# A change to a kernel

A Trainium2 kernel in raw Bass. Each change is traced through the code before it is run; then its result is given, and at the end why.

## The inputs

From the reference program:

~~~python
D_MODEL = 1024
BATCH = 1
SEQ = 1024
DEPTH = 1
CHUNK = 64
Q_BLOCK = 128
HEAD_DIM = D_MODEL // 16
NEG_INF = -1e30
H_A = 4
H_IDX = 4
D_IDX = HEAD_DIM // 2
TOPK_MAX = 256
H_B = 4
CONV_K = 4
H_C = 4
N_PREV_CHUNKS = 8
MAX_REL_PAST = 128
N_REL = CHUNK + MAX_REL_PAST
H_D = 4
DQ_D = HEAD_DIM // 2
W_A = H_A * HEAD_DIM
W_B = H_B * HEAD_DIM
W_C = H_C * HEAD_DIM
W_D = H_D * 2 * DQ_D
W_BRANCH = W_A
N_BRANCH = 4
COL_SIZES = (W_A, W_A, W_A, H_IDX * D_IDX, D_IDX, H_IDX,
             W_B, W_B, W_B, H_B, H_B, W_B,
             W_C, W_C, W_C,
             W_D, W_D, W_D)
C_IN = sum(COL_SIZES)
N_GROUPS = 4
EXPERTS_PER_GROUP = 8
N_EXPERTS = N_GROUPS * EXPERTS_PER_GROUP
TOP_K_INNER = 2
F_EXPERT = D_MODEL // 2
MOE_BLOCK = 128
kernel_name = 'hybrid_gated_dsa_mlstm_band_diffattn_hmoe'
_drawn_inputs = setup_inputs
def setup_inputs(seed: int = 0) -> dict:
    key = jax.random.key(seed)
    ks = jax.random.split(key, 24)
    f32 = jnp.float32
    nl = DEPTH
    def nrm(k, shape, scale):
        return jax.random.normal(k, shape, f32) * scale
    return {
        'x': nrm(ks[0], (BATCH, SEQ, D_MODEL), 1.0),
        'norm_mix_g': 1.0 + nrm(ks[1], (nl, D_MODEL), 0.01),
        'w_in': nrm(ks[2], (nl, D_MODEL, C_IN), D_MODEL ** -0.5),
        'conv_w': nrm(ks[3], (nl, CONV_K, 2 * W_B), CONV_K ** -0.5),
        'conv_b': nrm(ks[4], (nl, 2 * W_B), 0.01),
        'mlstm_i_bias': nrm(ks[5], (nl, H_B), 0.1),
        'mlstm_f_bias': jnp.linspace(3.0, 6.0, H_B, dtype=f32)[None, :] + nrm(ks[6], (nl, H_B), 0.1),
        'mlstm_norm_g': 1.0 + nrm(ks[7], (nl, W_B), 0.01),
        'relpos_bias': nrm(ks[8], (nl, H_C, N_REL), 0.1),
        'diff_lambda': nrm(ks[9], (nl, 4, DQ_D), 0.1),
        'diff_norm_g': 1.0 + nrm(ks[10], (nl, W_D), 0.01),
        'w_branch': nrm(ks[11], (nl, N_BRANCH, W_BRANCH, D_MODEL), W_BRANCH ** -0.5),
        'w_gate': nrm(ks[12], (nl, D_MODEL, N_BRANCH * D_MODEL), D_MODEL ** -0.5),
        'w_out': nrm(ks[13], (nl, D_MODEL, D_MODEL), (N_BRANCH * D_MODEL) ** -0.5),
        'norm_ffn_g': 1.0 + nrm(ks[14], (nl, D_MODEL), 0.01),
        'router_group_w': nrm(ks[15], (nl, D_MODEL, N_GROUPS), D_MODEL ** -0.5),
        'router_group_b': nrm(ks[16], (nl, N_GROUPS), 0.01),
        'router_expert_w': nrm(ks[17], (nl, D_MODEL, N_EXPERTS), D_MODEL ** -0.5),
        'router_expert_b': nrm(ks[18], (nl, N_EXPERTS), 0.01),
        'expert_w1': nrm(ks[19], (nl, N_EXPERTS, D_MODEL, F_EXPERT), D_MODEL ** -0.5),
        'expert_w3': nrm(ks[20], (nl, N_EXPERTS, D_MODEL, F_EXPERT), D_MODEL ** -0.5),
        'expert_w2': nrm(ks[21], (nl, N_EXPERTS, F_EXPERT, D_MODEL), F_EXPERT ** -0.5),
        'final_norm_g': 1.0 + nrm(ks[22], (D_MODEL,), 0.01),
    }
def setup_inputs(seed=0):
    import zlib
    import numpy as np
    out = dict(_drawn_inputs(seed))
    spreads = {}
    factors = {'norm_mix_g': 2.824,
     'conv_b': 27.349,
     'mlstm_i_bias': 64.0,
     'mlstm_norm_g': 45.869,
     'relpos_bias': 8.0,
     'diff_lambda': 4.0,
     'diff_norm_g': 27.688,
     'router_group_b': 31.801,
     'router_expert_b': 11.526,
     'final_norm_g': 31.862,
     'norm_ffn_g': 5.579}
    for name, (base, spread) in spreads.items():
        noise = np.random.default_rng([zlib.crc32(name.encode()), seed]).standard_normal(out[name].shape)
        drawn = base * np.exp(spread * noise) if base else spread * noise
        out[name] = jnp.asarray(drawn.astype(out[name].dtype))
    for name, factor in factors.items():
        out[name] = (out[name] * factor).astype(out[name].dtype)
    return out
~~~

## The kernel

This version passes the check below. Parts that the changes do not touch are left out, as marked.

~~~python
from contextlib import ExitStack
from functools import partial
import concourse.bass as bass
from concourse import mybir
F32 = mybir.dt.float32
F32R = mybir.dt.float32r
I32 = mybir.dt.int32
U32 = mybir.dt.uint32
ALU = mybir.AluOpType
ACT = mybir.ActivationFunctionType
AX = mybir.AxisListType
P = 128
SEQ = 1024
DM = 1024
NT = SEQ // P
KC = DM // P
CH = 64
HD = 64
NH = 4
W = NH * HD
DI = 32
# ... lines 22 to 28 left out
NG, EG, NE = 4, 8, 32
FE = 512
FT = FE // P
CAP = 96
# ... lines 33 to 39 stand in the diff
NGT = 4 * KC
# ... lines 41 to 53 left out
def chained(eng, chain):
    sem, count = chain
    def link(ins):
        count[0] += 1
        ins.then_inc(sem, 1)
        eng.wait_ge(sem, count[0])
    return link
def build(nc, a):
    ctx = ExitStack()
    with ctx:
        first = 16512
        ctx.enter_context(nc.sbuf_tensor("sbuf_room", [P, 207 * 256], F32))
        def sb(name, shape, at_kb, dt=F32):
            return nc.alloc_sbuf_tensor_at(name, shape, dt, offset=first + int(at_kb * KB))
        early = []
        def sem(name):
            return nc.alloc_semaphore(name=name)
# ... lines 71 to 73 left out
        def dram(name, shape, dt=F32):
            return nc.dram_tensor(name, shape, dt, kind="Internal").ap()
        s = Shared()
        s.sb, s.sem, s.dram = sb, sem, dram
        s.dve_chain, s.act_chain, s.pool_chain = ((sem(n), [0]) for n in ("dve_chain", "act_chain", "pool_chain"))
        s.psum = ctx.enter_context(nc.psum_tensor("psum", [P, 8, 512], F32))
# ... lines 80 to 128 left out
        s.shifted = dram("shifted", [P, NH, 768])
        s.negm_rows = dram("negm_rows", [NT, NH, P])
# ... lines 131 to 137 stand in the diff
        s.wb = [sb(f"wbr{i}", [P, 4, 2, P], 192 + 4 * i) for i in range(2)]
        s.wb_lo = [sb(f"wb_lo{i}", [P, 4, 2, P], 192 + 4 * i, F32R) for i in range(2)]
        s.wb_hi = [sb(f"wb_hi{i}", [P, 4, 2, P], (200, 172)[i], F32R) for i in range(2)]
        s.sem = early_sem
        project(nc, a, s)
        attend(nc, a, s)
        s.sem = late_sem = s.spare = sem
# ... lines 145 to 150 left out
            return nc.alloc_semaphore(name=name, num=numbers.pop(0))
# ... lines 152 to 161 stand in the diff
        s.ov_f = sb("ov_f", [1, 2, N_OV], 202.5)
        s.ov_i = sb("ov_i", [1, 2, N_OV], 202.75, I32)
# ... lines 164 to 170 left out
        s.a_high, s.a_low, s.a_used = sem("a_high"), sem("a_low"), sem("a_used")
# ... lines 172 to 175 left out
        def load_a(eng, e, j, q, done=None):
            eng.dma_start(s.wa[j][q][:, :, :, :], a["expert_up"][bass.ds(e, 1), q].rearrange("o p c m n -> (o p) c m n")
                          ).then_inc(s.wa_in[j][q] if done is None else done, 16)
        def load_b(eng, e, j, q, done=None):
# ... lines 180 to 182 left out
        s.sem = fresh_sem
        mix(nc, a, s)
        routing = route(nc, a, s)
        s.sem = late_sem
# ... lines 187 to 215 left out
    sb, sem, psum = s.sb, s.sem, s.psum
# ... lines 217 to 226 left out
    rows = [sb(f"rows{i}", [NH, SEQ], 64 + 4 * i) for i in range(4)]
# ... lines 228 to 258 left out
    squared = s.squared
# ... lines 260 to 890 left out
def attend(nc, a, s):
    sb, sem, psum = s.sb, s.sem, s.psum
# ... lines 893 to 897 left out
    zeros = sb("zeros", [CAP, DM], 191.25)
# ... lines 899 to 920 left out
    zeros_ready, zeros_stored, gate_taken = sem("zeros_ready"), sem("zeros_stored"), sem("gate_taken")
# ... lines 922 to 940 left out
    def before(u, of):
        mine = set(of(u))
        return max((v for v in range(u) if mine & set(of(v))), default=None)
# ... lines 944 to 961 left out
    BURST = 3 * KC
# ... lines 963 to 985 left out
    with nc.Block() as block:
        @block.sync
        def _(sp):
            def bring(kind, done):
# ... lines 990 to 993 left out
                dst = s.v1 if kind == "C" else s.v2
# ... lines 995 to 1000 left out
            for k in range(2 * NGT):
# ... lines 1002 to 1005 left out
# ... lines 1006 to 1015 stand in the diff
                for n, at in ((0, 12), (1, 41)):
                    if k == at:
# ... lines 1018 to 1022 left out
                if k == 54:
                    sp.wait_ge(out_normed, 2 * NT)
# ... lines 1025 to 1031 stand in the diff
            for k in range(2):
# ... lines 1033 to 1047 left out
        def _(act):
# ... lines 1049 to 1054 left out
            at, m = [0], [0]
            def copy_group():
# ... lines 1057 to 1059 left out
                if isinstance(what, str):
                    c, t0 = g0 % 2, g0 // 2 * 4
                    dst = k_of[what][:, c, t0 * P:(t0 + 4) * P]
                else:
                    dst = pt[m[0] % 4][:, 0:ng * P]
# ... lines 1065 to 1079 left out
            def scale(u):
# ... lines 1081 to 1431 left out
def mix(nc, a, s):
    sb, sem, psum = s.sb, s.sem, s.psum
# ... lines 1434 to 1438 left out
    NG_IN = 5
    gate = [sb(f"gate{i}", [P, SEQ], (160, 164, 168, 176, 180)[i]) for i in range(NG_IN)]
# ... lines 1441 to 1465 left out
    steps = [(d, m) for d in range(KC) for m in range(4)]
# ... lines 1467 to 1610 left out
def route(nc, a, s):
    sb, sem, psum = s.sb, s.sem, s.psum
# ... lines 1613 to 1616 left out
    ssq, rms = sb("ssq2", [P, NT], 201.5), sb("rms2", [P, NT], 201.5625)
    eps = sb("eps4", [P, 1], 201.625)
    hot_m, hot_c = sb("hot_m", [P, 2, NT, NE], 204.75, F32R), sb("hot_c", [P, 2, NT, CAP], 184, F32R)
# ... lines 1620 to 1632 left out
    hot = sb("r_hot", [P, 2, NT, NE], 178)
# ... lines 1634 to 1639 left out
    zeros = sb("zero_row", [P, DM // P], 177.9375)
# ... lines 1641 to 1643 left out
    out_ready, x2_ready, summed, rooted = sem("out_ready"), sem("x2_ready"), sem("summed4"), sem("rooted")
# ... lines 1645 to 1684 left out
        link = chained(pool, s.pool_chain)
# ... lines 1686 to 1691 left out
        exact = dict(allow_small_or_imprecise_dtypes=True)
# ... lines 1693 to 1716 left out
        late = s.late
# ... lines 1718 to 1756 left out
    def vector(dve):
        link = chained(dve, s.dve_chain)
# ... lines 1759 to 1908 left out
        link(nc.vector.tensor_reduce(out=v[:, 2, :], in_=g_e[:, :, :], axis=AX.X, op=ALU.add))
# ... lines 1910 to 1912 left out
        link(nc.vector.tensor_tensor(s.gates[:, 0, :], v[:, 7, :], v[:, 2, :], ALU.mult))
        link(nc.vector.tensor_tensor(s.gates[:, 1, :], s.gates[:, 0, :], v[:, 6, :], ALU.mult))
# ... lines 1915 to 1920 stand in the diff
            nc.tensor.matmul(at, triu[:, :], both[:, t0:t1, :].rearrange("p t e -> p (t e)"), start=True, stop=False)
            nc.tensor.matmul(at, ones[:, :], cum[:, t0:t1, :].rearrange("p t e -> p (t e)"), start=False,
# ... lines 1923 to 1964 left out
        def first_rows(rows, hots, stop=False, turn=False):
# ... lines 1966 to 2020 left out
        first_rows(h2[(EARLY + 1) % 2], oh_late[1][:, :], stop=True).then_inc(s.x_turned, 1)
# ... lines 2022 to 2025 left out
        def late_tokens():
# ... lines 2027 to 2032 stand in the diff
# ... lines 2033 to 2039 left out
    act_, hid = sb("gl", [CAP, FE], 192), sb("hid", [CAP, FE], 194)
    yo = [sb(f"yo{i}", [CAP, DM], 88 + 4 * i) for i in range(2)]
    idx = [sb(f"idx{i}", [CAP, 1], 200.5 + 0.0625 * i, I32) for i in range(2)]
    MORE = (SEQ - 1) // CAP
    late, asg = s.late, s.asg
    many = sb("l_many", [P, NE, MORE], 197)
    hot2, picked2 = sb("l_hot", [P, 2 * NT, NE], 198.25), sb("l_picked", [P, 2 * NT, NE], 204.75)
    cnt = sb("l_cnt", [P, 3, NE], 201)
# ... lines 2048 to 2053 stand in the diff
    idx_set, idx_seen = sem("idx_set"), sem("idx_seen")
    xT_ready, xT_high, xT_low = sem("xT_ready5"), sem("xT_high"), sem("xT_low")
    s.x_turned, s.rows_set = xT_ready, sem("rows_set")
    a_high, a_low, a_used = s.a_high, s.a_low, s.a_used
    b_high, b_low, b_used = sem("b_high"), sem("b_low"), sem("b_used")
    glu_ready, glu_half, hid_ready = sem("glu_ready"), sem("glu_half"), sem("hid_ready")
# ... lines 2060 to 2066 stand in the diff
    Y_END = 0
    hT_of = {False: (hT_hi, hT_lo), True: (xT_hi[0], xT_lo[0])}
    w_first = sb("w_first", [P, 2048], 88, F32R)
    def hi_a(i, j, q):
        at = w_hi[(6 * j + q) % 4]
        if isinstance(i, int) and (i, j) == (0, 0):
            at = s.w0_hi[q]
        elif isinstance(i, int) and (i, j, q) == (0, 1, 0):
            at = w_first
# ... lines 2076 to 2098 left out
    def y_banks(end=False):
        at = Y_END if end else Y
        return psum[0:CAP, at:at + 2, :]
# ... lines 2102 to 2108 left out
    def x_low_first(dve, r):
        dve.wait_ge(xT_high if r else s.x_half["high"], 1)
        nc.vector.tensor_tensor(half_of(xT_lo[0], r), psum[:, r, 0:4 * CAP], half_of(xT_hi[0], r).bitcast(F32),
                                ALU.subtract).then_inc(xT_low if r else s.x_half["low"], 1)
    s.x_low_first = x_low_first
    def loop(eng, body):
        for j in range(2):
            body(0, j, j == 0, False)
        with eng.Fori(1, NE // 2 - 1) as i:
            for j in range(2):
# ... lines 2119 to 2125 stand in the diff
            if before is not None:
# ... lines 2127 to 2134 stand in the diff
                for q in range(4):
                    sp.wait_ge(a_used, i * 8 + (4 * j - 8 + q + 1))
                    s.load_a(sp, i * 2 + j, j, q)
            if down:
                for q in range(2):
                    sp.wait_ge(b_used, i * 4 + (2 * j - 6 + q + 1))
                    s.load_b(sp, i * 2 + (j - 1), 1 - j, q)
        refill(1, 1, True, True)
        with sp.Fori(2, NE // 2) as i:
# ... lines 2144 to 2152 stand in the diff
            for q in range(4):
                s.load_a(sp, e, 0, q, ov["weights"])
# ... lines 2155 to 2157 left out
    def gpsimd(pool):
        def rows(j, done):
# ... lines 2160 to 2162 left out
        def body(i, j, start, last):
# ... lines 2164 to 2167 left out
            pool.tensor_copy(idx[j][:, :], s.tok_of[:, bass.ds(i * 2 + j, 1)]).then_inc(idx_set, 1)
            pool.wait_ge(idx_set, i * 2 + (j - 1))
# ... lines 2170 to 2179 stand in the diff
            pool.sem_inc(idx_seen, 1)
# ... lines 2181 to 2189 stand in the diff
            w_h = hi_a(i, j, q)
# ... lines 2191 to 2228 left out
        def body(i, j, start, last):
# ... lines 2230 to 2238 left out
            up(i, j, 1)
# ... lines 2240 to 2245 stand in the diff
            if not start:
# ... lines 2247 to 2253 left out
            if last:
# ... lines 2255 to 2260 stand in the diff
            pe.wait_ge(over_ready, 1)
            for q in range(2 * NT):
                ins = nc.tensor.matmul(psum[0:CAP, OVER, 0:N_OV + 1], over_c[:, q, :], over_b[:, q, :],
                                       start=(q == 0), stop=(q == 2 * NT - 1))
            ins.then_inc(over_used, 1)
        def body(b):
            pe.wait_ge(ov["rows"], b * 16 + 16)
            x_transposes(0).then_inc(ov["xT"], 1)
# ... lines 2269 to 2285 left out
    def scalar(act):
# ... lines 2287 to 2294 left out
        def high_b(i, j, q, used, end=False):
# ... lines 2296 to 2298 left out
            dst = hi_end(q) if end else hi_b(j, q)
            nc.scalar.activation(dst.rearrange("p f n -> p (f n)"),
                                 wb[j][q][:, :, :].rearrange("p f n -> p (f n)"), ACT.Copy).then_inc(b_high, 1)
        def x_high(i, j, first):
            act.wait_ge(xT_ready, i * 2 + (j + 1))
# ... lines 2304 to 2323 stand in the diff
            early = isinstance(i, int) and i == 0
            late = isinstance(i, int) and i == NE // 2 - 1
            if start:
# ... lines 2327 to 2330 left out
                nc.scalar.activation(half_of(xT_hi[0], 1), psum[:, 1, 0:4 * CAP], ACT.Copy).then_inc(xT_high, 1)
# ... lines 2332 to 2352 left out
            if not (start or last):
# ... lines 2354 to 2360 stand in the diff
            if late:
                for q in range(2):
                    high_b(i, 1, q, (a_used, i * 8 + 4), True)
            else:
# ... lines 2365 to 2374 stand in the diff
            act.wait_ge(ov["up"], b + 1)
            nc.scalar.activation(act_[:, :], psum[0:CAP, UP, :], ACT.Sigmoid).then_inc(ov["glu"], 1)
            act.wait_ge(ov["hT"], b + 1)
            nc.scalar.activation(h_flat(hT_ov), h_bank(), ACT.Copy).then_inc(ov["hT_taken"], 1)
            act.wait_ge(ov["y"], b + 1)
# ... lines 2380 to 2387 stand in the diff
            nc.vector.tensor_tensor(act_[:, :], psum[0:CAP, at, :], act_[:, :], ALU.mult).then_inc(half, 1)
            dve.wait_ge(half, value)
            return nc.vector.tensor_tensor(hid[:, :], psum[0:CAP, at + 1, :], act_[:, :], ALU.mult)
        def low_a(i, j, q):
            dve.wait_ge(a_high, i * 8 + (4 * j + q + 1))
            nc.vector.tensor_tensor(wa_lo[j][q][:, :, :, :].rearrange("p c m n -> p (c m n)"),
                                    wa[j][q][:, :, :, :].rearrange("p c m n -> p (c m n)"),
                                    hi_a(i, j, q).rearrange("p c m n -> p (c m n)").bitcast(F32),
                                    ALU.subtract).then_inc(a_low, 1)
        def low_b(i, j, q, end=False):
            dve.wait_ge(b_high, i * 4 + (2 * j + q + 1))
            high = hi_end(q) if end else hi_b(j, q)
            nc.vector.tensor_tensor(wb_lo[j][q][:, :, :].rearrange("p f n -> p (f n)"),
                                    wb[j][q][:, :, :].rearrange("p f n -> p (f n)"),
                                    high.rearrange("p f n -> p (f n)").bitcast(F32),
                                    ALU.subtract).then_inc(b_low, 1)
# ... lines 2404 to 2410 stand in the diff
            link(nc.vector.tensor_reduce(out=cnt[:, 0, :], in_=many[:, :, :], axis=AX.X, op=ALU.add))
            link(nc.vector.memset(cnt[:, 1, :], 1.0))
# ... lines 2413 to 2435 stand in the diff
            dve.wait_ge(glu_ready, i * 2 + (j + 1))
# ... lines 2437 to 2445 left out
            dve.wait_ge(hT_high, i * 2 + (j + 1))
# ... lines 2447 to 2454 stand in the diff
                low_b(i, 1, 0, True)
            else:
# ... lines 2457 to 2481 stand in the diff
            wide = [P, 2 * NT, N_OV + 1]
            nc.vector.tensor_tensor(over_b[:, :, :],
                                    late["b"][:, NE:NE + N_OV + 1].unsqueeze(1).to_broadcast(wide),
                                    line(5).unsqueeze(2).to_broadcast(wide), ALU.is_equal).then_inc(over_hot, 1)
            dve.wait_ge(over_hot, 1)
            for k in range(2):
                mine = slice(k * NT, (k + 1) * NT)
                ins = nc.vector.tensor_tensor(over_b[:, mine, :], over_b[:, mine, :].bitcast(F32),
                                              late["tok"][:, :].unsqueeze(2).to_broadcast([P, NT, N_OV + 1]),
                                              ALU.mult)
            ins.then_inc(over_ready, 1)
            dve.wait_ge(over_used, 1)
            nc.vector.tensor_copy(s.tok_of[:, NE:NE + N_OV], psum[0:CAP, OVER, 0:N_OV]).then_inc(over_tok, 1)
# ... lines 2495 to 2531 stand in the diff
            act.wait_ge(summed, t + 1)
            if t:
                act.wait_ge(rooted, t)
            nc.scalar.activation(junk[:, :], s.x2[t][:, :], ACT.Square,
                                 accum_out=ssq[:, t:t + 1]).then_inc(squared, 1)
            act.wait_ge(squared, NT + t + 1)
            nc.scalar.activation(rms[:, t:t + 1], ssq[:, t:t + 1], ACT.Sqrt, bias=eps[:, 0:1],
                                 scale=1.0 / DM).then_inc(rooted, 1)
# ... lines 2540 to 2561 stand in the diff
    w = i["w_in"][0].reshape(KC, P, -1)
    sizes = dict(qa=256, ka=256, va=256, qi=128, ki=32, wi=4, qb=256, kb=256, vb=256, ib=4, fb=4, ob=256,
                 qc=256, kc=256, vc=256, qd=256, kd=256, vd=256)
    col, at = {}, 0
    for n, z in sizes.items():
        col[n] = w[:, :, at:at + z]
# ... lines 2568 to 2571 left out
    out = {
# ... lines 2573 to 2588 left out
        "expert_up": np.stack([i[n][0].reshape(NE, 4, 2, P, FE) for n in ("expert_w1", "expert_w3")],
                              axis=4).transpose(0, 1, 3, 2, 4, 5),
# ... lines 2591 to 2610 left out
~~~

## The check

Each version is built for the chip and then run in the instruction-level simulator with its race detector on. The run must end, and the outputs must be finite and agree with the reference within bounds. A version can fail by a data race, a semaphore race, a deadlock, NaN or inf, wrong values, a read of memory that it has not written, or a refusal by the build. The simulator fills memory that was never written with NaN and refuses most reads of bytes that still belong to an earlier tile.

## Change 1, to the kernel above

~~~diff
--- before.py
+++ after.py
@@ -33,7 +33,9 @@
 N_OV = (2 * SEQ - NE) // CAP
 EARLY = 6
 ZERO_ROW = EARLY * P
-SLOTS = (NE + N_OV) * CAP
+LATE = 2
+NO_ROW = (NE - LATE) * CAP
+NO_ROW_OV = N_OV * CAP
 KB = 1024
 T_QI, T_KI, T_QB, T_KB, T_QC, T_KC, T_QA, T_KA, T_QD, T_KD = 0, 1, 2, 4, 6, 8, 10, 12, 14, 16
 NTT = 18
@@ -131,7 +133,7 @@
         s.spill = dram("spill", [2, P, 6 * SEQ])
         s.yT_back = dram("yT_back", [2, P, 2, SEQ])
         s.gate_pre = dram("gate_pre", [NGT, P, SEQ])
-        s.ys = dram("ys", [SLOTS, DM])
+        s.ys, s.ys_ov = dram("ys", [NO_ROW + 1, DM]), dram("ys_ov", [NO_ROW_OV + 1, DM])
         s.y_stored = [sem(f"y_stored{i}") for i in range(2)]
         s.x_in = [sem(f"x_in{i}") for i in range(NT)]
         s.squared = sem("squared")
@@ -152,10 +154,15 @@
         s.x2 = [sb(f"x2_{t}", [P, DM], 32 + 4 * t) for t in range(NT)]
         s.gates = sb("gates", [P, 2, NT], 202)
         s.row_of = sb("row_of", [P, 2 * NT], 202.125, I32)
+        s.ov_row = sb("ov_row", [P, 2 * NT], 206.75, I32)
+        s.slot_gate = sb("slot_gate", [CAP, NE], 200.25)
         s.tok_of = sb("tok_of", [CAP, NE + N_OV], 202.25, I32)
         s.totals = sb("totals", [P, NE], 203)
         s.asg = sb("asg", [P, 8, 2, NT], 203.125)
         s.late_ready, s.routed = sem("late_ready"), sem("routed")
+        s.gates_set, s.gates_summed = sem("gates_set"), sem("gates_summed")
+        s.rows_in = [sem(f"rows_in{t}") for t in range(NT)]
+        s.summed = sem("x2_summed")
         s.late = {n: sb("late_" + n, shape, at) for n, shape, at in (
             ("e", [P, NE], 196), ("steps", [P, (SEQ - 1) // CAP], 196.125), ("b", [P, NE + N_OV + 1], 196.25),
             ("c", [P, CAP], 196.5), ("tok", [P, NT], 196.875))}
@@ -1006,10 +1013,13 @@
                 sp.dma_start(s.gate_pre[k // 2, :, (k % 2) * 512:(k % 2 + 1) * 512], gate_out[k % 2][:, :]
                              ).then_inc(gate_stored[k % 2], 16)
                 if k in range(16, 30, 2):
-                    at = NE + (k - 16) // 2 * N_OV // 7
+                    at = (k - 16) // 2 * N_OV // 7
                     sp.wait_ge(zeros_ready, 1)
-                    sp.dma_start(s.ys[at * CAP:(at + N_OV // 7) * CAP, :].rearrange("(b p) n -> p b n", p=CAP),
+                    sp.dma_start(s.ys_ov[at * CAP:(at + N_OV // 7) * CAP, :].rearrange("(b p) n -> p b n", p=CAP),
                                  zeros[:, :].unsqueeze(1).to_broadcast([CAP, N_OV // 7, DM])).then_inc(zeros_stored, 16)
+                if k == 30:
+                    for rows, at in ((s.ys, NO_ROW), (s.ys_ov, NO_ROW_OV)):
+                        sp.dma_start(rows[at:at + 1, :], zeros[0:1, :]).then_inc(zeros_stored, 16)
                 if k == 9:
                     sp.dma_start(bias[:, :, :], bass.AP(s.shifted.tensor, P - 1,
                                                         [[NH * 768 - 1, P], [768, NH], [1, BAND]])).then_inc(bias_in, 16)
@@ -1025,7 +1035,7 @@
                     for n in range(2):
                         sp.dma_start(yT_again[n][:, :, :], s.yT_back[n]).then_inc(mix_in, 16)
                 if k == 56:
-                    sp.wait_ge(zeros_stored, 16 * 7)
+                    sp.wait_ge(zeros_stored, 16 * 9)
                     sp.wait_ge(y_ready, 2)
                     for d in range(2):
                         sp.dma_start(s.wb[d][:, :, :, :], a["w_branch"][d]).then_inc(mix_in, 16)
@@ -1915,6 +1925,10 @@
         numbers(EARLY, NT)
         dve.wait_ge(counted, 1)
         nc.vector.tensor_copy(s.totals[:, :], psum[:, 4, 0:NE]).then_inc(s.routed, 1)
+        for k in range(2):
+            ins = nc.vector.tensor_tensor(hot[:, k, :, :], hot[:, k, :, :],
+                                          s.gates[:, k, :].unsqueeze(2).to_broadcast([P, NT, NE]), ALU.mult)
+        ins.then_inc(s.gates_set, 1)
     def tensor(pe):
         def positions(t0, t1):
             at = psum[:, 7, t0 * NE:t1 * NE]
@@ -2027,6 +2041,14 @@
             pe.wait_ge(hot_ready, 2)
             tokens(EARLY, NT).then_inc(hot_used, 1)
         s.late_tokens = late_tokens
+        def slot_gates():
+            pe.wait_ge(s.gates_set, 1)
+            for k in range(2):
+                for t in range(NT):
+                    ins = nc.tensor.matmul(psum[0:CAP, 3, 0:NE], hot_c[:, k, t, :].bitcast(F32), hot[:, k, t, :],
+                                           start=(k == 0 and t == 0), stop=(k == 1 and t == NT - 1))
+            ins.then_inc(s.gates_summed, 1)
+        s.slot_gates = slot_gates
     return Engines(sync=sync, gpsimd=gpsimd, scalar=scalar, vector=vector, tensor=tensor)
 def experts(nc, a, s):
     sb, sem, psum = s.sb, s.sem, s.psum
@@ -2048,6 +2070,17 @@
     cmpj = sb("l_cmpj", [1, N_OV, NE], 197)
     over_b, over_c = sb("over_b", [P, 2 * NT, N_OV + 1], 0, F32R), sb("over_c", [P, 2 * NT, CAP], 4, F32R)
     OVER = 3
+    gate_slots, iota_set = sem("gate_slots"), sem("iota_set")
+    late_hot, late_low, late_ready = sem("late_hot"), sem("late_low"), sem("late_sums")
+    hotT = [sb(f"hotT{k}", [CAP, SEQ], 112 + 4 * k, F32R) for k in range(LATE)]
+    tok_iota = sb("tok_iota", [CAP, SEQ], 120)
+    tok_f = sb("tok_f", [CAP, LATE], 206.8125)
+    yl_hi = [sb(f"yl_hi{k}", [CAP, DM], 88 + 4 * k, F32R) for k in range(LATE)]
+    yl_lo = [sb(f"yl_lo{k}", [CAP, DM], 160 + 4 * k, F32R) for k in range(LATE)]
+    ov_rows = [sb(f"ov_rows{k}", [P, DM], 128 + 4 * k) for k in range(2)]
+    ov_in, ov_added, ov_listed = [sem(f"ov_in{k}") for k in range(2)], sem("ov_added"), sem("ov_listed")
+    def late_banks(t):
+        return (2, 4, 6, 0)[t % 4]
     ov_set, over_ready, over_used, over_tok = sem("ov_set"), sem("over_ready"), sem("over_used"), sem("over_tok")
     over_hot, ov_table = sem("over_hot"), sem("ov_table")
     table = sb("act_table", [P, 1], 203.875)
@@ -2060,7 +2093,7 @@
     hT_ready, hT_high, hT_low, y_taken = sem("hT_ready"), sem("hT_high"), sem("hT_low"), sem("y_taken")
     y_stored, y_half = s.y_stored, sem("y_half")
     ov = {n: sem("ov_" + n) for n in ("go", "idx", "rows", "weights", "xT", "xT_taken", "up", "glu", "half",
-                                      "hid", "hT", "hT_taken", "y", "y_taken", "stored")}
+                                      "hid", "hT", "hT_taken", "y", "y_taken", "stored", "chain")}
     UP, Y = 4, 6
     def up_bank(i, j):
         return Y if isinstance(i, int) and (i, j) == (0, 0) else UP
@@ -2119,7 +2152,7 @@
                 body(i, j, False, False)
         for j in range(2):
             body(NE // 2 - 1, j, False, j == 1)
-    def overflow(eng, body, before=None):
+    def overflow(eng, body, before=None, then=None):
         eng.wait_ge(ov_set, 1)
         blocks = eng.value_load(s.ov_i[0:1, 1, 0:1], min_val=0, max_val=N_OV)
         with eng.If(blocks > 0):
@@ -2127,8 +2160,15 @@
                 before()
             with eng.Fori(0, N_OV) as b:
                 body(b)
+            if then is not None:
+                then()
     def expert_of(eng, b):
         return eng.value_load(s.ov_i[0:1, 0, bass.ds(b, 1)], min_val=0, max_val=NE - 1)
+    s.fg, s.fg_in = sb("fg", [P, DM], 68), sem("fg_in")
+    def load_final_gain(sp):
+        sp.wait_ge(s.x_turned, NE)
+        sp.dma_start(s.fg[:, :], a["g_final"].partition_broadcast(P)).then_inc(s.fg_in, 16)
+    s.load_final_gain = load_final_gain
     def sync(sp):
         def refill(i, j, up, down):
             if up:
@@ -2144,9 +2184,11 @@
             for j in range(2):
                 refill(i, j, True, True)
         refill(NE // 2, 0, False, True)
+        s.load_final_gain(sp)
         def before():
             sp.wait_ge(ov_table, 1)
             sp.wait_ge(b_used, 2 * NE)
+            sp.wait_ge(late_ready, NT)
         def body(b):
             sp.wait_ge(ov["go"], b + 1)
             e = expert_of(sp, b)
@@ -2170,10 +2212,35 @@
             pool.sem_inc(idx_seen, 1)
             rows(j, xg_in[j])
         loop(pool, body)
+        exact = dict(allow_small_or_imprecise_dtypes=True)
+        pool.wait_ge(a_used, 4 * (NE - 1))
+        pool.iota(tok_iota[:, 0:ZERO_ROW], pattern=[[1, ZERO_ROW]], base=0, channel_multiplier=0, **exact)
+        pool.iota(tok_iota[:, ZERO_ROW:], pattern=[[1, SEQ - ZERO_ROW]], base=ZERO_ROW + 1, channel_multiplier=0,
+                  **exact).then_inc(iota_set, 1)
+        pool.wait_ge(s.rows_set, 1)
+        for j in range(2):
+            pool.wait_ge(y_stored[j], 16 * (NE // 2 - 1))
+        for k in range(2):
+            for t in range(NT):
+                if k:
+                    pool.wait_ge(s.rows_in[t], 16)
+                col = k * NT + t
+                pool.indirect_dma_start(s.x2[t][:, :], None, s.ys,
+                                        bass.IndirectOffsetOnAxis(ap=s.row_of[:, col:col + 1].bitcast(U32), axis=0),
+                                        compute_op=ALU.add).then_inc(s.rows_in[t], 16)
         def before():
             pool.wait_ge(over_tok, 1)
             pool.wait_ge(b_used, 2 * NE)
             pool.sem_inc(ov["go"], 1)
+        def then():
+            pool.wait_ge(ov_listed, 1)
+            for n in range(2 * NT):
+                if n >= 2:
+                    pool.wait_ge(ov_added, n - 1)
+                col = n % 2 * NT + n // 2
+                pool.indirect_dma_start(ov_rows[n % 2][:, :], None, s.ys_ov,
+                                        bass.IndirectOffsetOnAxis(ap=s.ov_row[:, col:col + 1].bitcast(U32), axis=0)
+                                        ).then_inc(ov_in[n % 2], 16)
         def body(b):
             pool.tensor_copy(idx[0][:, :], s.tok_of[:, bass.ds(b + NE, 1)]).then_inc(ov["idx"], 1)
             pool.wait_ge(ov["idx"], b + 1)
@@ -2181,9 +2248,7 @@
             rows(0, ov["rows"])
             pool.wait_ge(ov["stored"], b * 16 + 16)
             pool.sem_inc(ov["go"], 1)
-        overflow(pool, body, before)
-        for j in range(2):
-            pool.wait_ge(y_stored[j], 16 * (NE // 2 + j))
+        overflow(pool, body, before, then)
     def tensor(pe):
         def up(i, j, q):
             pe.wait_ge(a_low, i * 8 + (4 * j + q + 1))
@@ -2240,6 +2305,7 @@
             if start:
                 pe.wait_ge(xT_low, 1)
                 up(i, j, 2)
+                s.slot_gates()
             if not last:
                 pe.wait_ge(xg_in[1 - j], i * 16 + (16 + 16 * j))
                 x_transposes(1 - j).then_inc(xT_ready, 1)
@@ -2255,6 +2321,26 @@
                 down(i, 0, False, (1,))
         loop(pe, body)
         down(NE // 2 - 1, 1, False, end=True)
+        def late(t, k):
+            for h in range(2):
+                if t == 0:
+                    pe.wait_ge(late_low, k + 1 + k * h)
+                for r, y in enumerate((yl_hi[k], yl_lo[k])):
+                    ins = nc.tensor.matmul(psum[:, late_banks(t) + h, :], hotT[k][:, t * P:(t + 1) * P],
+                                           y[:, h * 512:(h + 1) * 512], start=(k == 0 and r == 0),
+                                           stop=(k == LATE - 1 and r == 1))
+            if k == LATE - 1:
+                ins.then_inc(late_ready, 1)
+        pe.wait_ge(late_hot, LATE)
+        late(0, 0)
+        late(1, 0)
+        late(0, 1)
+        late(1, 1)
+        for t in range(2, NT):
+            if t >= 4:
+                pe.wait_ge(s.summed, t - 3)
+            for k in range(LATE):
+                late(t, k)
         def before():
             pe.wait_ge(y_taken, NE - 1)
             pe.wait_ge(y_half, 2)
@@ -2304,20 +2390,26 @@
             if not first:
                 act.wait_ge(a_used, i * 8 + (4 * j - 4))
             nc.scalar.activation(x_flat(xT_hi[j]), x_banks(), ACT.Copy).then_inc(xT_high, 1)
-        def y_end(i):
-            act.wait_ge(y_stored[1], i * 16)
+        def y_late(k):
+            act.wait_ge(y_stored[k], 16 * (NE // 2 - 1))
+            col = NE - LATE + k
+            if k == 0:
+                act.wait_ge(b_used, 2 * (NE - 1))
+                nc.scalar.activation(yl_hi[0][:, :], y_banks().rearrange("p a b -> p (a b)"), ACT.Copy,
+                                     scale=s.slot_gate[:, col:col + 1]).then_inc(y_taken, 1)
+                return
             for h in range(2):
-                act.wait_ge(b_used, i * 4 + 3 + h)
-                half = slice(h * 512, (h + 1) * 512)
-                nc.scalar.activation(yo[1][:, half], y_banks(True)[:, h, :], ACT.Copy).then_inc(y_half, 1)
-                act.wait_ge(y_half, h + 1)
-                act.dma_start(s.ys[(i * 2 + 1) * CAP:(i * 2 + 2) * CAP, half], yo[1][:, half]).then_inc(y_stored[1], 16)
+                act.wait_ge(b_used, 2 * (NE - 1) + 1 + h)
+                nc.scalar.activation(yl_hi[1][:, h * 512:(h + 1) * 512], y_banks(True)[:, h, :], ACT.Copy,
+                                     scale=s.slot_gate[:, col:col + 1]).then_inc(y_half, 1)
         def y_out(i, j, first):
             act.wait_ge(b_used, i * 4 + (2 * j + 2))
             if not first:
                 act.wait_ge(y_stored[j], i * 16)
-            nc.scalar.activation(yo[j][:, :], y_banks().rearrange("p a b -> p (a b)"),
-                                 ACT.Copy).then_inc(y_taken, 1)
+            else:
+                act.wait_ge(gate_slots, 1)
+            nc.scalar.activation(yo[j][:, :], y_banks().rearrange("p a b -> p (a b)"), ACT.Copy,
+                                 scale=s.slot_gate[:, bass.ds(i * 2 + j, 1)]).then_inc(y_taken, 1)
             act.wait_ge(y_taken, i * 2 + (j + 1))
             act.dma_start(s.ys[bass.ds((i * 2 + j) * CAP, CAP), :], yo[j][:, :]).then_inc(y_stored[j], 16)
         def body(i, j, start, last):
@@ -2354,7 +2446,7 @@
                 act.wait_ge(b_used, i * 4 + 2 * j)
             nc.scalar.activation(h_flat(hT_of[last][0]), h_bank(), ACT.Copy).then_inc(hT_high, 1)
             if last:
-                y_out(i, 0, False)
+                y_late(0)
                 return
             for q in range(2):
                 high_b(i, j, q, (a_used, i * 8 + (4 * j + 4) + q + 1))
@@ -2365,10 +2457,8 @@
                 x_high(i + 1, j, False)
                 high_a(i + 1, j, 0, (a_used, i * 8 + (4 * j + 4 + 3)))
         loop(act, body)
-        y_end(NE // 2 - 1)
-        def before():
-            for j in range(2):
-                act.wait_ge(y_stored[j], 16 * (NE // 2 + j))
+        y_late(1)
+        nc.scalar.activation(table[:, :], s.totals[:, 0:1], ACT.Sqrt)
         def body(b):
             act.wait_ge(ov["xT"], b + 1)
             nc.scalar.activation(x_flat(xT_ov), x_banks(), ACT.Copy).then_inc(ov["xT_taken"], 1)
@@ -2380,8 +2470,10 @@
             nc.scalar.activation(yo[0][:, :], y_banks().rearrange("p a b -> p (a b)"),
                                  ACT.Copy).then_inc(ov["y_taken"], 1)
             act.wait_ge(ov["y_taken"], b + 1)
-            act.dma_start(s.ys[bass.ds((b + NE) * CAP, CAP), :], yo[0][:, :]).then_inc(ov["stored"], 16)
-        overflow(act, body, before)
+            act.dma_start(s.ys_ov[bass.ds(b * CAP, CAP), :], yo[0][:, :]).then_inc(ov["stored"], 16)
+        def then():
+            act.wait_ge(ov_added, 2 * NT)
+        overflow(act, body, then=then)
     def vector(dve):
         x_low = partial(s.x_low, dve)
         def glu(half, value, at=UP):
@@ -2404,7 +2496,16 @@
         link = chained(dve, s.dve_chain)
         def line(r):
             return asg[:, r, :, :].rearrange("p k t -> p (k t)")
-        def blocks_of_experts():
+        def early_rows():
+            link(nc.vector.tensor_scalar(line(3), line(0), float(CAP), None, ALU.is_lt))
+            link(nc.vector.scalar_tensor_tensor(out=line(4), in0=line(1), scalar=float(NE - LATE), in1=line(3),
+                                                op0=ALU.is_lt, op1=ALU.mult))
+            link(nc.vector.scalar_tensor_tensor(out=line(5), in0=line(1), scalar=float(CAP), in1=line(0),
+                                                op0=ALU.mult, op1=ALU.add))
+            link(nc.vector.scalar_tensor_tensor(out=line(5), in0=line(5), scalar=-float(NO_ROW), in1=line(4),
+                                                op0=ALU.add, op1=ALU.mult))
+            nc.vector.tensor_scalar(s.row_of[:, :], line(5), float(NO_ROW), None, ALU.add).then_inc(s.rows_set, 1)
+        def count_blocks():
             dve.wait_ge(s.late_ready, 1)
             link(nc.vector.tensor_tensor(many[:, :, :], s.totals[:, :].unsqueeze(2).to_broadcast([P, NE, MORE]),
                                          late["steps"][:, :].unsqueeze(1).to_broadcast([P, NE, MORE]), ALU.is_gt))
@@ -2413,23 +2514,38 @@
             link(nc.vector.tensor_tensor_scan(cnt[:, 2, :], cnt[:, 1, :], cnt[:, 0, :], 0.0, ALU.mult, ALU.add))
             nc.vector.tensor_copy(s.ov_i[:, 1, :], cnt[0:1, 2, NE - 1:NE].to_broadcast([1, N_OV])
                                   ).then_inc(ov_set, 1)
-            link(nc.vector.tensor_tensor(cnt[:, 0, :], cnt[:, 2, :], cnt[:, 0, :], ALU.subtract))
-            some = many[:, 0:2 * NT, :]
-            link(nc.vector.tensor_tensor(some, line(0).unsqueeze(2).to_broadcast([P, 2 * NT, MORE]),
-                                         late["steps"][:, :].unsqueeze(1).to_broadcast([P, 2 * NT, MORE]),
-                                         ALU.is_ge))
-            link(nc.vector.tensor_reduce(out=line(3), in_=some, axis=AX.X, op=ALU.add))
-            link(nc.vector.scalar_tensor_tensor(out=line(4), in0=line(3), scalar=-float(CAP), in1=line(0),
-                                                op0=ALU.mult, op1=ALU.add))
-            link(nc.vector.tensor_scalar(line(6), line(3), 1.0, None, ALU.min))
-            every = [P, 2 * NT, NE]
-            link(nc.vector.tensor_tensor(hot2[:, :, :], late["e"][:, :].unsqueeze(1).to_broadcast(every),
-                                         line(1).unsqueeze(2).to_broadcast(every), ALU.is_equal))
+        def late_rows():
+            link(nc.vector.tensor_copy(tok_f[:, :], s.tok_of[:, NE - LATE:NE]))
+            dve.wait_ge(iota_set, 1)
+            for k in range(LATE):
+                nc.vector.tensor_scalar(hotT[k][:, :], tok_iota[:, :], tok_f[:, k:k + 1], None, ALU.is_equal
+                                        ).then_inc(late_hot, 1)
+        def late_lows():
+            gate = [s.slot_gate[:, NE - LATE + k:NE - LATE + k + 1] for k in range(LATE)]
+            dve.wait_ge(y_taken, NE - 1)
+            nc.vector.scalar_tensor_tensor(out=yl_lo[0][:, :], in0=y_banks().rearrange("p a b -> p (a b)"),
+                                           scalar=gate[0], in1=yl_hi[0][:, :].bitcast(F32), op0=ALU.mult,
+                                           op1=ALU.subtract).then_inc(late_low, 1)
+            for h in range(2):
+                half = slice(h * 512, (h + 1) * 512)
+                dve.wait_ge(y_half, h + 1)
+                nc.vector.scalar_tensor_tensor(out=yl_lo[1][:, half], in0=y_banks(True)[:, h, :], scalar=gate[1],
+                                               in1=yl_hi[1][:, half].bitcast(F32), op0=ALU.mult,
+                                               op1=ALU.subtract).then_inc(late_low, 1)
+        def late_adds():
+            for t in range(NT):
+                dve.wait_ge(s.rows_in[t], 32)
+                dve.wait_ge(late_ready, t + 1)
+                at = late_banks(t)
+                nc.vector.tensor_tensor(s.x2[t][:, :], psum[:, at:at + 2, :].rearrange("p a b -> p (a b)"),
+                                        s.x2[t][:, :], ALU.add).then_inc(s.summed, 1)
         def body(i, j, start, last):
             end = isinstance(i, int) and i == NE // 2 - 1
             if start:
                 low_a(0, 0, 3)
                 low_a(0, 1, 0)
+                dve.wait_ge(s.gates_summed, 1)
+                nc.vector.tensor_copy(s.slot_gate[:, :], psum[0:CAP, 3, 0:NE]).then_inc(gate_slots, 1)
                 x_low(0, 1)
                 low_a(0, 1, 1)
             ni, nj = (i, 1) if j == 0 else (i + 1, 0)
@@ -2447,8 +2563,9 @@
             nc.vector.tensor_tensor(h_flat(t_lo), h_bank(), h_flat(t_hi).bitcast(F32),
                                     ALU.subtract).then_inc(hT_low, 1)
             if last:
-                blocks_of_experts()
                 return
+            if end:
+                early_rows()
             for q in range(2):
                 low_b(i, j, q)
             if end:
@@ -2457,25 +2574,44 @@
                 x_low(i + 1, j)
                 low_a(i + 1, j, 0)
         loop(dve, body)
-        every = [P, 2 * NT, NE]
-        link(nc.vector.tensor_tensor(picked2[:, :, :], hot2[:, :, :],
-                                     cnt[:, 0, :].unsqueeze(1).to_broadcast(every), ALU.mult))
-        link(nc.vector.tensor_reduce(out=line(2), in_=picked2[:, :, :], axis=AX.X, op=ALU.add))
-        link(nc.vector.scalar_tensor_tensor(out=line(5), in0=line(3), scalar=float(NE - 1), in1=line(2),
-                                            op0=ALU.add, op1=ALU.add))
-        link(nc.vector.tensor_tensor(line(5), line(5), line(1), ALU.subtract))
-        link(nc.vector.tensor_tensor(line(5), line(5), line(6), ALU.mult))
-        link(nc.vector.tensor_tensor(line(5), line(5), line(1), ALU.add))
-        link(nc.vector.scalar_tensor_tensor(out=line(7), in0=line(5), scalar=float(CAP), in1=line(4),
-                                            op0=ALU.mult, op1=ALU.add))
-        nc.vector.tensor_copy(s.row_of[:, :], line(7)).then_inc(s.rows_set, 1)
-        some = [1, N_OV, NE]
-        link(nc.vector.tensor_tensor(cmpj[:, :, :], late["b"][0:1, 0:N_OV].unsqueeze(2).to_broadcast(some),
-                                     cnt[0:1, 2, :].unsqueeze(1).to_broadcast(some), ALU.is_ge))
-        link(nc.vector.tensor_reduce(out=s.ov_f[:, 0, :], in_=cmpj[:, :, :], axis=AX.X, op=ALU.add))
-        link(nc.vector.tensor_scalar(s.ov_f[:, 0, :], s.ov_f[:, 0, :], float(NE - 1), None, ALU.min))
-        nc.vector.tensor_copy(s.ov_i[:, 0, :], s.ov_f[:, 0, :]).then_inc(ov_table, 1)
+        count_blocks()
+        late_rows()
+        late_lows()
+        late_adds()
         def before():
+            linked = chained(dve, (ov["chain"], [0]))
+            linked(nc.vector.tensor_tensor(cnt[:, 0, :], cnt[:, 2, :], cnt[:, 0, :], ALU.subtract))
+            some = many[:, 0:2 * NT, :]
+            linked(nc.vector.tensor_tensor(some, line(0).unsqueeze(2).to_broadcast([P, 2 * NT, MORE]),
+                                         late["steps"][:, :].unsqueeze(1).to_broadcast([P, 2 * NT, MORE]),
+                                         ALU.is_ge))
+            linked(nc.vector.tensor_reduce(out=line(3), in_=some, axis=AX.X, op=ALU.add))
+            linked(nc.vector.scalar_tensor_tensor(out=line(4), in0=line(3), scalar=-float(CAP), in1=line(0),
+                                                op0=ALU.mult, op1=ALU.add))
+            linked(nc.vector.tensor_scalar(line(6), line(3), 1.0, None, ALU.min))
+            every = [P, 2 * NT, NE]
+            linked(nc.vector.tensor_tensor(hot2[:, :, :], late["e"][:, :].unsqueeze(1).to_broadcast(every),
+                                         line(1).unsqueeze(2).to_broadcast(every), ALU.is_equal))
+            linked(nc.vector.tensor_tensor(picked2[:, :, :], hot2[:, :, :],
+                                         cnt[:, 0, :].unsqueeze(1).to_broadcast(every), ALU.mult))
+            linked(nc.vector.tensor_reduce(out=line(2), in_=picked2[:, :, :], axis=AX.X, op=ALU.add))
+            linked(nc.vector.scalar_tensor_tensor(out=line(2), in0=line(3), scalar=-1.0, in1=line(2),
+                                                op0=ALU.add, op1=ALU.add))
+            linked(nc.vector.scalar_tensor_tensor(out=line(7), in0=line(2), scalar=float(CAP), in1=line(4),
+                                                op0=ALU.mult, op1=ALU.add))
+            linked(nc.vector.scalar_tensor_tensor(out=line(7), in0=line(7), scalar=-float(NO_ROW_OV), in1=line(6),
+                                                op0=ALU.add, op1=ALU.mult))
+            nc.vector.tensor_scalar(s.ov_row[:, :], line(7), float(NO_ROW_OV), None, ALU.add).then_inc(ov_listed, 1)
+            linked(nc.vector.scalar_tensor_tensor(out=line(5), in0=line(2), scalar=float(NE), in1=line(1),
+                                                op0=ALU.add, op1=ALU.subtract))
+            linked(nc.vector.tensor_tensor(line(5), line(5), line(6), ALU.mult))
+            linked(nc.vector.tensor_tensor(line(5), line(5), line(1), ALU.add))
+            some = [1, N_OV, NE]
+            linked(nc.vector.tensor_tensor(cmpj[:, :, :], late["b"][0:1, 0:N_OV].unsqueeze(2).to_broadcast(some),
+                                         cnt[0:1, 2, :].unsqueeze(1).to_broadcast(some), ALU.is_ge))
+            linked(nc.vector.tensor_reduce(out=s.ov_f[:, 0, :], in_=cmpj[:, :, :], axis=AX.X, op=ALU.add))
+            linked(nc.vector.tensor_scalar(s.ov_f[:, 0, :], s.ov_f[:, 0, :], float(NE - 1), None, ALU.min))
+            nc.vector.tensor_copy(s.ov_i[:, 0, :], s.ov_f[:, 0, :]).then_inc(ov_table, 1)
             dve.wait_ge(a_used, 4 * NE)
             nc.vector.tensor_tensor(over_c[:, :, :], late["c"][:, :].unsqueeze(1).to_broadcast([P, 2 * NT, CAP]),
                                     line(4).unsqueeze(2).to_broadcast([P, 2 * NT, CAP]), ALU.is_equal)
@@ -2495,37 +2631,35 @@
         def body(b):
             dve.wait_ge(ov["glu"], b + 1)
             glu(ov["half"], b + 1).then_inc(ov["hid"], 1)
-        overflow(dve, body, before)
+        def then():
+            for n in range(2 * NT):
+                t, k = n // 2, n % 2
+                dve.wait_ge(ov_in[k], 16 * (t + 1))
+                if k:
+                    dve.wait_ge(ov_added, n)
+                nc.vector.scalar_tensor_tensor(out=s.x2[t][:, :], in0=ov_rows[k][:, :],
+                                               scalar=s.gates[:, k, t:t + 1], in1=s.x2[t][:, :], op0=ALU.mult,
+                                               op1=ALU.add).then_inc(ov_added, 1)
+            dve.wait_ge(ov_added, 2 * NT)
+        overflow(dve, body, before, then)
     return Engines(sync=sync, gpsimd=gpsimd, tensor=tensor, scalar=scalar, vector=vector)
 def combine(nc, a, s):
     sb, sem = s.sb, s.sem
-    ya = [sb(f"ya{i}", [P, DM], 96 + 4 * i) for i in range(NT)]
-    yb = [sb(f"yb{i}", [P, DM], 128 + 4 * i) for i in range(NT)]
-    fg = sb("fg", [P, DM], 68)
-    junk = sb("junk6", [P, DM], 164)
+    out = [sb(f"out{i}", [P, DM], 96 + 4 * i) for i in range(NT)]
+    junk = sb("junk6", [P, DM], 168)
     ssq, rms, eps = sb("ssq6", [P, NT], 203.75), sb("rms6", [P, NT], 203.78125), sb("eps6", [P, 1], 203.8125)
-    fg_in, eps_set = sem("fg_in"), sem("eps_set")
-    squared = s.squared
-    y_in = [sem(f"y_in{t}") for t in range(NT)]
+    fg, fg_in, eps_set = s.fg, s.fg_in, sem("eps_set")
+    squared, summed = s.squared, s.summed
     stored = s.x_in
-    summed, rooted, final = sem("summed6"), sem("rooted6"), sem("final")
+    rooted, final = sem("rooted6"), sem("final")
     def sync(sp):
-        sp.wait_ge(s.x_turned, NE)
-        sp.dma_start(fg[:, :], a["g_final"].partition_broadcast(P)).then_inc(fg_in, 16)
         for t in range(NT):
             sp.wait_ge(final, t + 1)
-            sp.dma_start(a["out"][t * P:(t + 1) * P, :], ya[t][:, :]).then_inc(stored[t], 16)
+            sp.dma_start(a["out"][t * P:(t + 1) * P, :], out[t][:, :]).then_inc(stored[t], 16)
         for t in range(NT):
             sp.wait_ge(stored[t], 48)
     def gpsimd(pool):
         pool.memset(eps[:, :], EPS).then_inc(eps_set, 1)
-        pool.wait_ge(s.rows_set, 1)
-        for t in range(NT):
-            for k, dst in enumerate((ya, yb)):
-                col = k * NT + t
-                pool.indirect_dma_start(dst[t][:, :], None, s.ys,
-                                        bass.IndirectOffsetOnAxis(ap=s.row_of[:, col:col + 1].bitcast(U32), axis=0)
-                                        ).then_inc(y_in[t], 16)
     def scalar(act):
         act.wait_ge(eps_set, 1)
         for t in range(NT):
@@ -2540,22 +2674,11 @@
     def vector(dve):
         link = chained(dve, s.dve_chain)
         dve.wait_ge(fg_in, 16)
-        def finish(t):
+        for t in range(NT):
             dve.wait_ge(rooted, t + 1)
             link(nc.vector.reciprocal(rms[:, t:t + 1], rms[:, t:t + 1]))
-            nc.vector.scalar_tensor_tensor(out=ya[t][:, :], in0=s.x2[t][:, :], scalar=rms[:, t:t + 1], in1=fg[:, :],
-                                           op0=ALU.mult, op1=ALU.mult).then_inc(final, 1)
-        for t in range(NT):
-            x2 = s.x2[t][:, :]
-            dve.wait_ge(y_in[t], 32)
-            link(nc.vector.scalar_tensor_tensor(out=x2, in0=ya[t][:, :], scalar=s.gates[:, 0, t:t + 1], in1=x2,
-                                                op0=ALU.mult, op1=ALU.add))
-            link(nc.vector.scalar_tensor_tensor(out=x2, in0=yb[t][:, :], scalar=s.gates[:, 1, t:t + 1], in1=x2,
-                                                op0=ALU.mult, op1=ALU.add))
-            nc.vector.engine_nop().then_inc(summed, 1)
-            if t:
-                finish(t - 1)
-        finish(NT - 1)
+            nc.vector.scalar_tensor_tensor(out=out[t][:, :], in0=s.x2[t][:, :], scalar=rms[:, t:t + 1],
+                                           in1=fg[:, :], op0=ALU.mult, op1=ALU.mult).then_inc(final, 1)
     return Engines(sync=sync, gpsimd=gpsimd, scalar=scalar, vector=vector)
 def laid_out(i):
     import numpy as np
~~~

### Trace

1. Hunks in order.
   - Constants: LATE=2, NO_ROW=30·96=2880, N_OV=2016//96=21, NO_ROW_OV=2016.
   - DRAM: `ys` [2881, 1024], `ys_ov` [2017, 1024].
   - build: `ov_row` 206.75, `slot_gate` 200.25, and semaphores.
   - attend: zero fill goes to `ys_ov`, plus two one-row stores; the wait becomes 144.
   - route: `hot` is scaled by the gates; `slot_gates` runs in bank 3.
   - experts: tiles `hotT`, `tok_iota`, `tok_f`, `yl_hi`, `yl_lo`, `ov_rows`.
   - sync: early gain load, and a wait on late_ready. gpsimd: iota and accumulating gathers.
   - tensor: `late` matmuls. scalar: `y_late`, gated `y_out`.
   - vector: row tables split, late adds, overflow adds.
   - combine: only norm and store remain.

2. Zero rows. k=16..28 gives at=0,3,..,18, three blocks each, which covers 21·96=2016 rows. The stores number 7+2=9, and 16·9=144 matches the wait. `zeros_ready` is waited at k=16, before k=30 on the same engine. Closed.

3. Small tiles.
   - `hot_m` and `picked2` run 204.75 to 206.75; `ov_row` takes 64 bytes to 206.8125; `tok_f` takes 8 more. The room is 207 KiB, so this fits with 184 bytes to spare.
   - `slot_gate` is 128 bytes, 200.25 to 200.375, between `l_hot` (ends 200.25) and `idx` (200.5).

4. Does the gate matmul compute the right thing? `hot_c` holds position one-hots, and `hot` becomes expert one-hots times gates. Contracting over tokens, k and t gives one gate per (slot, expert), and zero for an empty slot. Both operands are viewed as F32. The group is start at (0,0), stop at (1,7). `gates` were written through `link`, so they have landed before the scaling.

5. Does something overwrite `hot` (178–180) or `hot_c` (184–190) before the matmul? `slot_gates` stands in the first tensor body after `up(i, j, 2)`. The initial load of expert 1's down weights is not in the printed sync code, because `refill(1, 1, True, True)` comes first there. Its address and waits are left out, so no overlap can be shown. This is the open risk.

6. Start-up cycle? PE waits `gates_set`, which DVE raises at the end of route. DVE does `low_a(0,0,3)` and `low_a(0,1,0)`, then waits `gates_summed`. `slot_gates` needs nothing from that DVE body. ACT waits `gate_slots` only in the first `y_out`. No cycle in the printed lines.

7. `early_rows`: line3 = pos<96, line4 = (expert<30)·line3, line5 = (96e+pos−2880)·line4, then +2880. Expert 29 slot 95 gives 2879; an overflowed or late assignment gives 2880, the zero row. Every step that feeds the next is linked, and the chain runs only in static code. It is placed in body(15,0) after the `last` return, so it runs once.

8. `y_stored` counts. `y_out` covers experts 0 to 29: 15 stores per parity, 240 each. Pool waits 16·15=240 for both, then gathers. `y_late(0)` writes `yl_hi[0]` at 88, the bytes of `yo[0]`, after the same 240; `yl_hi[1]` does likewise at 92. `y_taken` reaches 30+1=31, which `late_lows` and the tensor `before` want. `b_used` 62 is expert 30, and 63 and 64 are the halves of expert 31.

9. Accumulating gathers. Each x2[t] gets k=0; then k=1 waits `rows_in[t]` 16. The Trainium skill's DMA page says an accumulate can lose a write that lands between its read and write, and that the earlier semaphore must be waited for. That wait closes it. DVE touches x2[t] only after 32. Accumulate from GpSimd is the permitted path, and repeated source rows are only reads.

10. Iota and one-hots. Pool waits a_used 124=4·31, so expert 30's up tiles are done. The iota gives 0..767, then 769..1024, skipping the zero row 768. DVE waits `iota_set`, makes `hotT[k]` from `tok_f`, and raises `late_hot` to 2. What empty slots carry is not shown; that table's writer is left out.

11. `late` waits. k=0 wants late_low 1; k=1, h=0 wants 2; k=1, h=1 wants 3. DVE raises 1 after the full `yl_lo[0]`, then 2 and 3 per half. In the order late(0,0), late(1,0), late(0,1), late(1,1), `late_banks` keeps t=0 in banks 2–3 and t=1 in banks 4–5, so no open group shares a bank.

12. Bank conflicts. t=2 uses 6–7 and t=3 uses 0–1, the y banks of experts 30 and 31. ACT reads them first (`y_taken`, `y_half`), DVE after, and PE has passed late_low 3 by then. t=4 waits summed 1, t=7 waits summed 4. DVE reads two banks only after late_ready t+1. The PSUM page's rule of guarding by bank is met.

13. Precision and operands: `yl_lo` is y·gate minus `yl_hi`, with one PSUM input and one SBUF input plus a pointer scalar. `hotT` is exact, so high plus low gives the sum at nearly full precision.

14. Overflow.
   - PE's `before` waits over_ready, which DVE raises after all late adds, so banks 0–1 and 3 are free. SP waits late_ready 8 before reloading tiles over `hotT`.
   - Line 2 becomes base+blocks−1, so ov_row = block·96 + (pos − 96·line3), else 2016. Adding NE and subtracting e restores the old line 5.
   - In `then`, n-th gathers alternate `ov_rows`, waiting ov_added n−1 for the reuse; DVE waits 16·(t+1), and ov_added n before the second add on a tile. First adds hit another x2 tile.

15. Moved reads. `fg` at 68 now loads before overflow, still after x_turned 32; what overflow rows occupy is left out. `junk6` at 168 stands clear of `yl_lo` (ends 168). `out[4..6]` reuse 112–124 only after DVE has seen late_ready 8. ACT waits ov_added 16 in the overflow branch, so it does not square x2 early.

16. Weighing. No printed line gives a certain fault. The riskiest new access with printed guards is the accumulation into x2, closed by `pool.wait_ge(s.rows_in[t], 16)` and `dve.wait_ge(s.rows_in[t], 32)`. The longer life of `hot` and `hot_c` in step 5 is the remaining exposure; a fault there would be a data race. The forecast is a pass.

Verdict before the run: it passes the check (chance of passing: 67 in 100).

### Result

The version passed the check. It also gave the right result on a Trainium2 chip.

## Why change 1 passed

A near version deadlocked:

~~~text
DeadlockException: Deadlock detected!
simulate(): machine quiescent with 17 timeline(s) still parked — deadlock:
  core 0 I-10941: parked on SemWait { wait: SyncWait { sync_type: semaphore, id: 204, ant_name: Some("final"), wait_mode: sem_ge_imm, wait_value: Some(1), wait_reg: None }, receive_overhead_ns: 0 }
  core 0 I-13725: parked on SemWait { wait: SyncWait { sync_type: semaphore, id: 100, ant_name: Some("dve_chain"), wait_mode: sem_ge_imm, wait_value: Some(830), wait_reg: None }, receive_overhead_ns: 7 }
[cut]
~~~

From that version to this one:

~~~diff
--- before.py
+++ after.py
@@ -2094,5 +2094,5 @@
     y_stored, y_half = s.y_stored, sem("y_half")
     ov = {n: sem("ov_" + n) for n in ("go", "idx", "rows", "weights", "xT", "xT_taken", "up", "glu", "half",
-                                      "hid", "hT", "hT_taken", "y", "y_taken", "stored")}
+                                      "hid", "hT", "hT_taken", "y", "y_taken", "stored", "chain")}
     UP, Y = 4, 6
     def up_bank(i, j):
@@ -2580,35 +2580,36 @@
         late_adds()
         def before():
-            link(nc.vector.tensor_tensor(cnt[:, 0, :], cnt[:, 2, :], cnt[:, 0, :], ALU.subtract))
+            linked = chained(dve, (ov["chain"], [0]))
+            linked(nc.vector.tensor_tensor(cnt[:, 0, :], cnt[:, 2, :], cnt[:, 0, :], ALU.subtract))
             some = many[:, 0:2 * NT, :]
-            link(nc.vector.tensor_tensor(some, line(0).unsqueeze(2).to_broadcast([P, 2 * NT, MORE]),
+            linked(nc.vector.tensor_tensor(some, line(0).unsqueeze(2).to_broadcast([P, 2 * NT, MORE]),
                                          late["steps"][:, :].unsqueeze(1).to_broadcast([P, 2 * NT, MORE]),
                                          ALU.is_ge))
-            link(nc.vector.tensor_reduce(out=line(3), in_=some, axis=AX.X, op=ALU.add))
-            link(nc.vector.scalar_tensor_tensor(out=line(4), in0=line(3), scalar=-float(CAP), in1=line(0),
+            linked(nc.vector.tensor_reduce(out=line(3), in_=some, axis=AX.X, op=ALU.add))
+            linked(nc.vector.scalar_tensor_tensor(out=line(4), in0=line(3), scalar=-float(CAP), in1=line(0),
                                                 op0=ALU.mult, op1=ALU.add))
-            link(nc.vector.tensor_scalar(line(6), line(3), 1.0, None, ALU.min))
+            linked(nc.vector.tensor_scalar(line(6), line(3), 1.0, None, ALU.min))
             every = [P, 2 * NT, NE]
-            link(nc.vector.tensor_tensor(hot2[:, :, :], late["e"][:, :].unsqueeze(1).to_broadcast(every),
+            linked(nc.vector.tensor_tensor(hot2[:, :, :], late["e"][:, :].unsqueeze(1).to_broadcast(every),
                                          line(1).unsqueeze(2).to_broadcast(every), ALU.is_equal))
-            link(nc.vector.tensor_tensor(picked2[:, :, :], hot2[:, :, :],
+            linked(nc.vector.tensor_tensor(picked2[:, :, :], hot2[:, :, :],
                                          cnt[:, 0, :].unsqueeze(1).to_broadcast(every), ALU.mult))
-            link(nc.vector.tensor_reduce(out=line(2), in_=picked2[:, :, :], axis=AX.X, op=ALU.add))
-            link(nc.vector.scalar_tensor_tensor(out=line(2), in0=line(3), scalar=-1.0, in1=line(2),
+            linked(nc.vector.tensor_reduce(out=line(2), in_=picked2[:, :, :], axis=AX.X, op=ALU.add))
+            linked(nc.vector.scalar_tensor_tensor(out=line(2), in0=line(3), scalar=-1.0, in1=line(2),
                                                 op0=ALU.add, op1=ALU.add))
-            link(nc.vector.scalar_tensor_tensor(out=line(7), in0=line(2), scalar=float(CAP), in1=line(4),
+            linked(nc.vector.scalar_tensor_tensor(out=line(7), in0=line(2), scalar=float(CAP), in1=line(4),
                                                 op0=ALU.mult, op1=ALU.add))
-            link(nc.vector.scalar_tensor_tensor(out=line(7), in0=line(7), scalar=-float(NO_ROW_OV), in1=line(6),
+            linked(nc.vector.scalar_tensor_tensor(out=line(7), in0=line(7), scalar=-float(NO_ROW_OV), in1=line(6),
                                                 op0=ALU.add, op1=ALU.mult))
             nc.vector.tensor_scalar(s.ov_row[:, :], line(7), float(NO_ROW_OV), None, ALU.add).then_inc(ov_listed, 1)
-            link(nc.vector.scalar_tensor_tensor(out=line(5), in0=line(2), scalar=float(NE), in1=line(1),
+            linked(nc.vector.scalar_tensor_tensor(out=line(5), in0=line(2), scalar=float(NE), in1=line(1),
                                                 op0=ALU.add, op1=ALU.subtract))
-            link(nc.vector.tensor_tensor(line(5), line(5), line(6), ALU.mult))
-            link(nc.vector.tensor_tensor(line(5), line(5), line(1), ALU.add))
+            linked(nc.vector.tensor_tensor(line(5), line(5), line(6), ALU.mult))
+            linked(nc.vector.tensor_tensor(line(5), line(5), line(1), ALU.add))
             some = [1, N_OV, NE]
-            link(nc.vector.tensor_tensor(cmpj[:, :, :], late["b"][0:1, 0:N_OV].unsqueeze(2).to_broadcast(some),
+            linked(nc.vector.tensor_tensor(cmpj[:, :, :], late["b"][0:1, 0:N_OV].unsqueeze(2).to_broadcast(some),
                                          cnt[0:1, 2, :].unsqueeze(1).to_broadcast(some), ALU.is_ge))
-            link(nc.vector.tensor_reduce(out=s.ov_f[:, 0, :], in_=cmpj[:, :, :], axis=AX.X, op=ALU.add))
-            link(nc.vector.tensor_scalar(s.ov_f[:, 0, :], s.ov_f[:, 0, :], float(NE - 1), None, ALU.min))
+            linked(nc.vector.tensor_reduce(out=s.ov_f[:, 0, :], in_=cmpj[:, :, :], axis=AX.X, op=ALU.add))
+            linked(nc.vector.tensor_scalar(s.ov_f[:, 0, :], s.ov_f[:, 0, :], float(NE - 1), None, ALU.min))
             nc.vector.tensor_copy(s.ov_i[:, 0, :], s.ov_f[:, 0, :]).then_inc(ov_table, 1)
             dve.wait_ge(a_used, 4 * NE)
~~~

The place most easily broken is the vector engine's chain. `chained` raises `count[0]` while the program is built, but the semaphore rises only when the instruction runs. `before` sits under `eng.If(blocks > 0)`, so its 17 chained instructions can be counted and then skipped.

The near version used `link` there, on `s.dve_chain`, which `combine` takes up again with `chained(dve, s.dve_chain)`. With the branch skipped, the semaphore would stay 17 below the built count. The message fits: I-13725 is parked on `dve_chain` at 830, and I-10941 on `final` at 1. The waiter is likely `combine`'s first chained `reciprocal`, since no `final` has risen; the message names neither the instruction's kind nor the branch taken.

Here `linked = chained(dve, (ov["chain"], [0]))` counts on a semaphore of its own from zero, inside the branch. A skipped branch then leaves `dve_chain` equal to its count. `count_blocks`, `early_rows` and `late_rows` keep `link` but run unconditionally. The old kernel ran the table arithmetic outside the branch, which protected it.

The rule comes from the code and the message. That the branch was skipped follows from the stall and the repair together: the two versions differ only in the semaphore on which these 17 instructions count, and had the branch run, `dve_chain` would have matched its built count.

The trace in hindsight. Recounted, the figures hold: `ov_row` ends at 206.8125 KiB, each `y_stored` parity reaches 240 after 15 stores, `y_taken` reaches 31, `b_used` is 62 after expert 30, and `late_low` reaches 3.

The deciding point was only brushed. Step 7 says of `early_rows` that "the chain runs only in static code", which is true, but step 14 walks the overflow branch without the new `linked` chain or the built count that `combine` inherits. The forecast therefore did not rest on the line that the near version lacked.

Step 5 left the life of `hot` and `hot_c` open on left-out lines; step 10 the empty-slot value; step 15 the overflow tiles near `fg`. The pass shows no fault on the path that was run; the overflow branch was likely not run.

To carry over. When chained instructions move under a run-time `If`, check that their build-time count is not carried into waits after the branch; a semaphore used only inside the branch, with its own count, keeps the later waits reachable.
